# Transformer block with differential attention, gated linear recurrence and squared-ReLU MLP

A Trainium2 kernel in Tile, and a series of changes to it. Each change is traced through the code, then its result is given.

The kernel handles 512 tokens of width 1024 in float32, splitting most matmul operands into a high and a low F32R part and summing three products in PSUM. `attention` goes through 8 heads in four query blocks each: VectorE adds the Toeplitz bias tile `toep` and finds the row maximum, ScalarE takes Exp, and TensorE transposes and multiplies by the values, while a recurrent branch built by `rnn_chunk` uses a scan on VectorE. The MLP is written as a list of `Task` objects for Strassen-like products; `lay_out` gives each a start time from its `after` edges, and its results are added from PSUM into the residual tile `x2`. `InOrder` chains the instructions of VectorE, ScalarE, GpSimd and, in the MLP, TensorE in the order in which the code issues them. The framework derives the semaphores and slot waits from the tile accesses.

## The inputs

The reference program's inputs, by name, type and shape:

~~~text
x: float32 [1, 512, 1024]
norm_mix_g: float32 [1, 1024]
w_in: float32 [1, 1024, 7168]
q_norm_g: float32 [1, 64]
k_norm_g: float32 [1, 64]
lambda_q1: float32 [1, 64]
lambda_k1: float32 [1, 64]
lambda_q2: float32 [1, 64]
lambda_k2: float32 [1, 64]
subln_g: float32 [1, 128]
conv_w: float32 [1, 4, 1024]
conv_b: float32 [1, 1024]
w_rg_a: float32 [1, 8, 128, 128]
b_rg_a: float32 [1, 8, 128]
w_rg_x: float32 [1, 8, 128, 128]
b_rg_x: float32 [1, 8, 128]
lru_lambda: float32 [1, 1024]
w_proj_attn: float32 [1, 1024, 1024]
w_proj_rnn: float32 [1, 1024, 1024]
w_out: float32 [1, 1024, 1024]
norm_mlp_g: float32 [1, 1024]
w_up: float32 [1, 1024, 4096]
w_down: float32 [1, 4096, 1024]
rel_bias: float32 [32, 8]
~~~

## The kernel

This version passes the check below. Parts that the changes do not touch are left out, as marked.

~~~python
import heapq
import math
import random
from contextlib import ExitStack
import numpy as np
import concourse.bass as bass
import concourse.tile as tile
from concourse import mybir
from concourse.masks import make_identity
from concourse._compat import with_exitstack
F32 = mybir.dt.float32
F32R = mybir.dt.float32r
I32 = mybir.dt.int32
AF = mybir.ActivationFunctionType
ALU = mybir.AluOpType
AX = mybir.AxisListType
ORDER = mybir.DependencyInfo(mybir.DependencyClass.NoSync, mybir.DependencyReason.DATA)
P = 128
S = 512
DM = 1024
NT = S // P
KT = DM // P
NH = 8
DFF = 4096
EPS = 1e-6
LAMBDA_INIT = 0.8 - 0.6 * math.exp(0.0)
NBUCKET = 32
TW = 640
MASKED = -1e30
C_CW, C_CB, C_BA, C_BX, C_LM, C_QG, C_KG, C_SG, C_G1, C_G2 = 0, 32, 40, 48, 56, 64, 65, 66, 67, 75
NSM = 83
@with_exitstack
def tile_block(ctx: ExitStack, tc: tile.TileContext, x, w_in, w_rga, w_rgx, w_pa, w_pr, w_o,
               w_up, w_dn, rel_bias, smalls, lamv, onehot, out):
    nc = tc.nc
    cp = ctx.enter_context(tc.tile_pool(name="cp", bufs=1))
    dp = ctx.enter_context(tc.tile_pool(name="dp", bufs=1, space=bass.MemoryType.DRAM))
    wp = ctx.enter_context(tc.tile_pool(name="wp", bufs=3))
    hp = ctx.enter_context(tc.tile_pool(name="hp", bufs=1))
    sm = ctx.enter_context(tc.tile_pool(name="sm", bufs=4))
    sm.tile([P, 16], F32, name="apart", bufs=1)
    es_ps = ExitStack()
    def psum_pool(name):
        es_ps.close()
        return es_ps.enter_context(tc.tile_pool(name=name, bufs=1, space=bass.MemoryType.PSUM, reuse_waits="tile"))
# ... lines 46 to 48 left out
    class InOrder:
        def __init__(self, engine):
            self.engine = engine
        def __getattr__(self, op):
            f = getattr(self.engine, op)
            def go(*a, **k):
                ins = f(*a, **k)
                i = ins.ins if hasattr(ins, "ins") else ins
                if self.engine in last:
                    tc.add_manual_dep(i, last[self.engine], ORDER, reason="order")
                last[self.engine] = i.name
                return ins
            return go
    V, A, G, T = InOrder(nc.vector), InOrder(nc.scalar), InOrder(nc.gpsimd), nc.tensor
    def psum(tag):
        return pp.tile([P, 512], F32, tag=tag, name=tag, bufs=nb[tag])
    slots = [4]
    def weight_pair(shift, own=None):
        ts = [(own or wp).tile([P, 1024 + 64], F32R, tag=t, name=t, bufs=1 if own else 4) for t in ("whi", "wlo")]
        return [t[:, shift // 4:shift // 4 + 1024].rearrange("p (k c) -> p k c", k=4) for t in ts]
    class Weights:
        def __init__(self, ahead, raws):
            self.reqs, self.raw, self.units, self.shift = [], [], [], []
            self.pos, self.done, self.ahead, self.raws = 0, 0, ahead, raws
        def cols(self, w, c0, shift=0, k0=0, n=KT):
            for k0 in range(k0, k0 + n, 4):
                self.reqs.append((w[k0 // 4, c0 // 256], 4))
                self.shift.append(shift)
            return self
        def fetch(self):
            while len(self.raw) < min(len(self.reqs), len(self.units) + self.raws):
                src, a = self.reqs[len(self.raw)]
                raw = wp.tile([P, a, 1024 // a], F32, tag="wraw", name="wraw", bufs=2)
# ... lines 82 to 92 left out
            def rest():
                V.tensor_tensor(out=lo, in0=raw, in1=hi.bitcast(F32), op=ALU.subtract)
                self.raw[n] = None
                self.fetch()
# ... lines 97 to 100 left out
        def pump(self):
            if slots[0] > 0 and len(self.units) < min(len(self.reqs), self.pos + self.ahead):
                self.cast()
        def get(self):
            if len(self.units) == self.pos:
                self.cast()
            self.pos += 1
            return self.units[self.pos - 1]
        def free(self):
            slots[0] += 1
    def mm3(o, l, r, first, last):
        T.matmul(o, l[0], r[0], start=first, stop=False)
        T.matmul(o, l[0], r[1], start=False, stop=False)
        T.matmul(o, l[1], r[0], start=False, stop=last)
    def split(hi, lo, src, scale=None):
        if scale is None:
            A.copy(hi, src)
# ... lines 118 to 158 left out
    def run(g):
        for _ in g:
            pass
# ... lines 162 to 170 left out
    def chain(*gs):
        for g in gs:
            yield from g
    ident = cp.tile([P, P], F32, name="ident")
    make_identity(nc, ident)
    ones = cp.tile([P, 1], F32, name="ones")
    G.memset(ones, 1.0)
    mhalf = cp.tile([P, 16], F32, name="mhalf")
    G.memset(mhalf, -0.5)
    def rstd_of(dst, ss, n, width):
        t = sm.tile([P, width], F32, tag="ms", name="ms")
        V.tensor_scalar(out=t, in0=ss, scalar1=1.0 / n, scalar2=EPS, op0=ALU.mult, op1=ALU.add)
        G.tensor_tensor(out=dst, in0=t, in1=mhalf[:, :width], op=ALU.pow)
    class Halves:
        def __init__(self, name, skip):
            self.a = hp.tile([P, 14 * S + 16], F32R, tag="hT", name=name)[:, skip:skip + 14 * S].rearrange("p (k s) -> p k s", s=S)
            self.b = hp.tile([P, 2 * S + 48], F32R, tag="tail", name="tail")[:, :2 * S].rearrange("p (k s) -> p k s", s=S)
        def __getitem__(self, j):
            return Half(self, j)
    class Half:
        def __init__(self, both, j):
            self.both, self.j = both, j
        def __getitem__(self, at):
            k = 8 * self.j + at[1]
            return self.both.a[:, k, at[2]] if k < 14 else self.both.b[:, k - 14, at[2]]
    hT = Halves("hT", 16)
    smt = cp.tile([P, NSM], F32, name="smt")
    def h_act(k):
        return hT[0][:, k, :], hT[1][:, k, :]
    def h_tok(k, t):
        ts = slice(t * P, (t + 1) * P)
        return hT[0][:, k, ts], hT[1][:, k, ts]
    def tok_proj(bank, ws, t):
        b = bank[:, 256 * (t % 2):256 * (t % 2) + 256]
        for k in range(KT):
            w = ws[k // 4]
            mm3(b, h_tok(k, t), (w[0][:, k % 4, :], w[1][:, k % 4, :]), k == 0, k == KT - 1)
            if t == NT - 1 and k % 4 == 3:
                wa.free()
        wa.pump()
    OQ, OK_, OV, OX, OG, OGA, OGR = (j * DM for j in range(7))
# ... lines 212 to 229 left out
    for j in range(4):
        wb.cols(w_o, 256 * j, 64)
    R, aT, mT = [None] * KT, [None] * NH, [None] * KT
    tgr, tga = [None] * KT, [None] * KT
    es_act = ExitStack()
    stg = es_act.enter_context(tc.tile_pool(name="stg", bufs=1, side="right"))
    summed = [{p: dp.tile([P, 1024], F32, name=f"up{n}{p}") for p in ("M5", "M7", "M6", "M4")} for n in range(2, 8, 2)]
    def weight_sums(behind):
        t = stg.tile([P, 1024], F32, name="sum")
        G.tensor_copy(t[:, :1], behind[:, :1])
        for n in range(2, 8, 2):
            for blocks in (((0, None), (1, "M5"), (3, "M6"), (2, "M4")), ((1, None), (3, "M7"))):
                for b, p in blocks:
                    if p:
                        G.dma_start(t, w_up[n, b], accum_op=ALU.add)
                        G.dma_start(summed[n // 2 - 1][p], t)
                    else:
                        G.dma_start(t, w_up[n, b])
    es_act.enter_context(tc.tile_pool(name="pad", bufs=1, side="right")).tile([P, 24], F32, name="pad")
    actp = es_act.enter_context(tc.tile_pool(name="actp", bufs=16, side="right", reuse_waits="tile"))
    def unit(name, dt=F32R):
        return actp.tile([P, 2, S], dt, tag="unit", name=name)
    def gate_out(dst, j, ps, rb=None):
        u = unit("gate", F32)
        for c in range(2):
            src = ps[c]
            if rb is not None:
                src = u[:, c, :]
                V.tensor_tensor(out=src, in0=ps[c], in1=rb, op=ALU.mult)
            A.activation(u[:, c, :], src, AF.Tanh, scale=0.5)
            dst[2 * j + c] = u[:, c, :]
    with tc.tile_pool(name="p1", bufs=1) as p1:
        zero = p1.tile([P, 256], F32R, name="zero")
        V.memset(zero.bitcast(F32), 0.0)
        pw = psum("acc")
        I = InOrder(nc.tensor)
        for n in range(17):
            I.matmul(pw[:, :256], zero[:, :P], zero, start=True, stop=True)
        ssq = p1.tile([P, S], F32, name="ssq")
        xT = p1.tile([P, KT, S], F32, name="xT")
        hu = [p1.tile([P, KT, S], F32R, name=f"hu{z}", tag=f"hu{z}") for z in range(2)]
        raws = [[(wp if u else p1).tile([P, 4, 256], F32, name="wraw", tag="wraw", bufs=2) for u in range(2)] for z in range(2)]
        pieces = ((0, 1), (1, 2), (2, 4), (4, 6), (6, 8))
        def load_w(z, k0, k1):
            c0 = 256 * (k0 % 4)
            nc.sync.dma_start(raws[z][k0 // 4][:, k0 % 4:(k1 - 1) % 4 + 1, :],
                              w_in[k0 // 4, OGA // 256 + z][:, c0:c0 + 256 * (k1 - k0)].rearrange("p (k c) -> p k c", c=256))
        warm = cp.tile([P, 1], F32, name="warm")
# ... lines 278 to 289 left out
        for k0, k1 in pieces:
# ... lines 291 to 298 left out
            for k in range(k0, k1):
                sq = ssq if k == 0 else p1.tile([P, S], F32, tag="sq", name="sq", bufs=2)
# ... lines 301 to 315 left out
        rs = sm.tile([P, NT], F32, tag="rs4", name="rs4")
# ... lines 317 to 320 left out
        rb = p1.tile([P, S], F32, name="rb")
# ... lines 322 to 341 left out
    qg = cp.tile([P, 1], F32, name="qg")
    V.tensor_scalar(out=qg, in0=smt[:, C_QG:C_QG + 1], scalar1=0.125, scalar2=None, op0=ALU.mult)
    kg = smt[:, C_KG:C_KG + 1]
    sg = cp.tile([P, 1], F32, name="sg")
    V.tensor_scalar(out=sg, in0=smt[:, C_SG:C_SG + 1], scalar1=1.0 - LAMBDA_INIT, scalar2=None, op0=ALU.mult)
    hb = cp.tile([P, 16], F32, name="hb")
    V.tensor_scalar(out=hb, in0=smt[:, C_BA:C_BA + 16], scalar1=0.5, scalar2=None, op0=ALU.mult)
    lneg = cp.tile([P, 1], F32, name="lneg")
    sp = cp.tile([P, 2, KT], F32, name="sp")
    tdram = dp.tile([NH, TW], F32, name="tdram")
    trep = [dp.tile([1, P * TW], F32, name=f"trep{h}", tag=f"trep{h}") for h in range(NH)]
    rdram = dp.tile([NH, S], F32, name="rdram")
    es_at = ExitStack()
    wk = es_at.enter_context(tc.tile_pool(name="wk", bufs=1, reuse_waits="tile"))
    t2 = {n: wk.tile([P, 2], F32, name=n) for n in ("ls", "le")}
    t8 = [wk.tile([P, KT], F32, name=n) for n in ("ab", "e", "den", "s", "s2", "po", "tmp", "mxl")]
    wk.tile([P, 32], F32, name="apart2")
    halves = slice(0, 64), slice(64, P)
    toep = {}
    def toep_in(h):
        toep[h] = wk.tile([P, S], F32, tag="toep", name="toep", bufs=2)
        t0 = trep[h][0:1, :]
        nc.sync.dma_start(toep[h], bass.AP(tensor=t0.tensor, offset=t0.offset + 127, ap=[[TW - 1, P], [1, S]]))
    kl = [wk.tile([P, 2, S], F32R, tag=f"kl{n}", name=f"kl{n}") for n in range(3)]
# ... lines 366 to 368 left out
    PT = []
    for half in range(2):
        PT.append([wk.tile([P, 2 + 2 * half, 256], F32R, name=f"pt{half}{z}", tag=f"pt{half}{z}") for z in range(2)])
        for z in range(2):
            G.memset(PT[half][z][:, 1 + 2 * half, 0:P].bitcast(F32), 0.0)
    wk.tile([P, 16], F32, name="apart")
    def work(name):
        return wk.tile([P, S], F32, tag="pe", name=name, bufs=5)
    def bias_table():
# ... lines 378 to 383 left out
        rb = sm.tile([64, 32], F32, name="rbt", tag="rbt", bufs=1)
# ... lines 385 to 437 left out
    def qkv_pair(j, qk, v):
# ... lines 439 to 445 left out
        def normed_a(b, qn):
            n = wk.tile([P, S], F32, tag="qn", name="qn", bufs=4)
            A.activation(n, b, AF.Square)
            ss = sm.tile([P, 8], F32, tag="ss8", name="ss8")
            V.tensor_reduce(out=ss, in_=n.rearrange("p (g d) -> p g d", g=8), axis=AX.X, op=ALU.add)
            rs = sm.tile([P, 8], F32, tag="rs8", name="rs8")
# ... lines 452 to 454 left out
        def normed_b(b, n, rs):
            V.tensor_tensor(out=n.rearrange("p (g d) -> p g d", g=8), in0=b.rearrange("p (g d) -> p g d", g=8),
                            in1=rs.rearrange("p (g o) -> p g o", o=1).broadcast_to([P, 8, 64]), op=ALU.mult)
# ... lines 458 to 463 left out
            def low(dst, c):
                V.scalar_tensor_tensor(out=dst, in0=ps[halves[c], :], scalar=gsc[halves[c], :], in1=d[halves[c], c, :].bitcast(F32), op0=ALU.mult, op1=ALU.subtract)
            def high(c, rows):
                A.activation(d[rows, c, :], ps[halves[c], :], AF.Copy, scale=gsc[halves[c], :])
# ... lines 468 to 484 left out
        for o, qi, gsc in ((OK_, 1, kg), (OQ, 0, qg), (OV, None, None)):
            for t, cost in enumerate(proj(o, banks[o])):
# ... lines 487 to 490 left out
                if t % 2 == 1:
# ... lines 492 to 494 left out
                    else:
                        vt = wk.tile([P, 2, 2, 256], F32R, tag="v", name="v", bufs=4)
# ... lines 497 to 508 left out
    def attention(fills, qks, vs, pads):
        st = {}
        def place(s):
            return s // NT, s % NT
        def logits(s):
# ... lines 514 to 516 left out
            N = max(256, P * (i + 1))
            lg = [psum("at"), psum("at")]
            for c in range(2):
                for z in (1, 2):
                    T.matmul(lg[c][:, :N], qT[:, c, i * P:(i + 1) * P], qk[h % 2, z][:, c, :N], start=z == 1, stop=z == 2)
            st[s] = lg
        def soft_a(s):
            h, i = place(s)
            n = P * (i + 1)
            lg = st[s]
            nm = sm.tile([P, 2], F32, tag="nm", name="nm", bufs=8)
            pe = [work("pe") for _ in range(2)]
            for c in range(2):
                V.tensor_tensor_reduce(out=pe[c][:, :n], in0=lg[c][:, :n], in1=toep[h][:, 384 - P * i:512], scale=-1.0,
                                       scalar=3e38, op0=ALU.add, op1=ALU.min, accum_out=nm[:, c:c + 1])
            if i == 0:
                st["sums", h] = sm.tile([P, 2, NT], F32, tag="sums", name="sums", bufs=3)
            sums = st["sums", h]
            for c in range(2):
                A.activation(pe[c][:, :n], pe[c][:, :n], AF.Exp, scale=-1.0, bias=nm[:, c:c + 1], accum_out=sums[:, c, i:i + 1])
            st[s] = pe
        def soft_b(s):
            h, i = place(s)
            n = P * (i + 1)
            pe, sums = st[s], st["sums", h]
            rc = sm.tile([P, 1], F32, tag="rc", name="rc")
            V.reciprocal(rc, sums[:, 1, i:i + 1])
            r2 = sm.tile([P, 1], F32, tag="r2", name="r2")
            V.scalar_tensor_tensor(out=r2, in0=sums[:, 0, i:i + 1], scalar=lneg, in1=rc, op0=ALU.mult, op1=ALU.mult)
            V.scalar_tensor_tensor(out=pe[0][:, :n], in0=pe[1][:, :n], scalar=r2, in1=pe[0][:, :n], op0=ALU.mult, op1=ALU.add)
            st[s] = pe[0]
        def turn(s):
            i = s % NT
            tp = psum("at")
            for b in range(i + 1):
                T.transpose(out=tp[:, b * P:(b + 1) * P], in_=st[s][:, b * P:(b + 1) * P], identity=ident)
            tv = tp[:, :P * (i + 1)].rearrange("p (b q) -> p b q", b=i + 1)
            half, qs = i // 2, slice((i % 2) * P, (i % 2) * P + P)
            pt = PT[half]
            hi, lo = (pt[z][:, :i + 1, qs] for z in range(2))
            A.copy(hi, tv)
            st["low", s] = lo, tv, hi
        def turn_low(s):
            lo, tv, hi = st["low", s]
            V.tensor_tensor(out=lo, in0=tv, in1=hi.bitcast(F32), op=ALU.subtract)
        def av(s):
            h, i = place(s)
            half = i // 2
            pt = PT[half]
            if half == 0:
                st["av", h] = psum("at")
            o = st["av", h]
            for k in range(i + 1):
# ... lines 570 to 573 left out
        def post_a(h):
            o = st["av", h]
            of = wk.tile([P, S], F32, tag="of", name="of", bufs=2)
            sq = wk.tile([P, S], F32, tag="osq", name="osq")
# ... lines 578 to 580 left out
        def post_b(h):
# ... lines 582 to 586 left out
            se = sm.tile([P, NT], F32, tag="se", name="se", bufs=1)
            V.scalar_tensor_tensor(out=se, in0=s0, scalar=EPS, in1=s0, op0=ALU.mult, op1=ALU.mult)
            ms = sm.tile([P, NT], F32, tag="ms", name="ms")
            V.scalar_tensor_tensor(out=ms, in0=ps[:, :NT], scalar=1.0 / P, in1=se, op0=ALU.mult, op1=ALU.add)
            rs = sm.tile([P, NT], F32, tag="rs4", name="rs4")
            G.tensor_tensor(out=rs, in0=ms, in1=mhalf[:, :NT], op=ALU.pow)
            G.dma_start(rdram[h, :].rearrange("(p t) -> p t", p=P), rs)
        def post_c(h):
            rb_ = wk.tile([P, S], F32, tag="rb", name="rb")
            G.dma_start(rb_, rdram[h:h + 1, :].broadcast_to([P, S]))
            st["rb", h] = rb_
# ... lines 598 to 604 left out
        def at(step, f, *a):
            acts.setdefault(step, []).append((f, a))
# ... lines 607 to 642 left out
    def rnn_chunk(j, rp):
        def w2(name, dt=F32, bufs=2):
            return rp.tile([P, S], dt, tag=name, name=name, bufs=bufs)
        graw = rp.tile([P, 2, 2, P], F32, tag="graw", name="graw")
        for z, wsrc in enumerate((w_rga, w_rgx)):
            nc.sync.dma_start(graw[:, z], wsrc[2 * j:2 * j + 2].rearrange("n e f -> e n f"))
        gw = [rp.tile([P, 2, 2, P], F32R, tag=f"gw{z}", name=f"gw{z}") for z in range(2)]
# ... lines 650 to 662 left out
            def tap(n):
                sh = 3 - n
                for c in both:
                    xc = d[c]["xc"]
                    V.scalar_tensor_tensor(out=xc[:, sh:], in0=px[c][:, :S - sh], scalar=cw(n, c), in1=xc[:, sh:], op0=ALU.mult, op1=ALU.add)
            def tail():
                for c in both:
                    d[c]["x2"] = w2("xh", F32R), w2("xl", F32R)
                    split(*d[c]["x2"], d[c]["xc"])
# ... lines 672 to 684 left out
            def e():
                for c in both:
                    V.scalar_tensor_tensor(out=d[c]["q"], in0=d[c]["q"], scalar=1.0, in1=pg[c], op0=ALU.add, op1=ALU.mult)
# ... lines 688 to 702 left out
        def lru():
            def a():
                for c in both:
                    w, ae = d[c]["th"][0], d[c]["ae"]
                    V.scalar_tensor_tensor(out=w, in0=ae, scalar=1.0, in1=w, op0=ALU.add, op1=ALU.mult)
# ... lines 708 to 713 left out
            def e():
                for c in both:
                    V.scalar_tensor_tensor(out=d[c]["th"][1], in0=d[c]["th"][1], scalar=1.0, in1=d[c]["xc"], op0=ALU.add, op1=ALU.mult)
            def f():
                for c in both:
                    w = d[c]["th"][0]
                    A.activation(w, w, AF.Identity, scale=-1.0, bias=ones)
            def g():
                for c in both:
                    V.tensor_tensor(out=d[c]["th"][1], in0=d[c]["th"][1], in1=d[c]["ae"], op=ALU.mult)
            def h():
                for c in both:
                    V.tensor_tensor_scan(out=d[c]["ae"], data0=d[c]["th"][0], data1=d[c]["th"][1], initial=0.0, op0=ALU.mult, op1=ALU.add)
            def i():
                for c in both:
                    V.scalar_tensor_tensor(out=d[c]["q"], in0=d[c]["q"], scalar=0.5, in1=d[c]["ae"], op0=ALU.mult, op1=ALU.mult)
            def k():
                for c in both:
                    t = 2 * j + c
                    R[t] = rp.tile([P, 2, S], F32R, tag="R", name="R", bufs=8)
                    split(R[t][:, 0, :], R[t][:, 1, :], d[c]["q"])
            return [e, a, b, f, g, h, i, k]
        return conv, gelu, gates, lru
    def gate(dst, js):
        for j in js:
            yield from cols_proj(wa, h_act, lambda ps: gate_out(dst, j, ps), nb["at"] == 5)
    def y_attn():
        for j in range(4):
            def done(ps, j=j):
                for c in range(2):
                    d = tga[2 * j + c]
                    V.scalar_tensor_tensor(out=d, in0=d, scalar=1.0, in1=ps[c], op0=ALU.add, op1=ALU.mult)
# ... lines 746 to 792 left out
    with tc.tile_pool(name="rp", bufs=1, reuse_waits="tile") as rp:
# ... lines 794 to 838 left out
    fin = ctx.enter_context(tc.tile_pool(name="fin", bufs=1, reuse_waits="tile"))
    h2 = fin.tile([P, 16 * 1024 + 64], F32R, name="h2")
    onesr = h2[:, :1]
    h2 = h2[:, 48:48 + 16 * 1024].rearrange("p (r i f s) -> p r i f s", r=2, i=4, f=8)
    x2 = fin.tile([P, KT, S], F32, name="x2")
    for k in range(0, KT, 2):
        nc.sync.dma_start(x2[:, k:k + 2, :], x[:, k * S:(k + 2) * S].rearrange("p (k s) -> p k s", s=S))
    r2 = fin.tile([P, S], F32, name="r2")
    scratch = fin.tile([P, 4, S], F32, tag="us1", name="scratch")
# ... lines 848 to 850 left out
    def hi_part(dst, src):
        A.copy(dst[:, 0], src)
    def lo_part(dst, src):
        V.tensor_tensor(out=dst[:, 1], in0=src, in1=dst[:, 0].bitcast(F32), op=ALU.subtract)
    def sums_to(fs, a21, a11, a22, a12):
        for m, (x, y, op) in enumerate(((a21, a22, ALU.subtract), (fs[:, 0], a11, ALU.subtract), (a11, a21, ALU.subtract), (a12, fs[:, 1], ALU.add))):
            V.tensor_tensor(out=fs[:, m], in0=x, in1=y, op=op)
    def merged(j):
        def done(ps):
            q = [fin.tile([P, 2, 256], F32, tag=f"q{j % 2 * 2 + c}", name="q") for c in range(2)]
# ... lines 861 to 868 left out
            def sums():
                fs = fin.tile([P, 4, 256], F32, tag="fs", name="fs")
# ... lines 871 to 885 left out
    FORM = {"M1": 0, "M4": 1, "M2": 2, "M5": 3, "M6": 4, "M7": 5, "M3": 6}
    ACT8 = {"M1": 0, "M4": 3, "M2": 2, "M5": 4, "M6": 5, "M7": 6, "M3": 7}
    BANK = {"M2": "X", "M5": "Z", "M3": "Z"}
# ... lines 889 to 891 left out
    def products(kind, a, order=ORDER7):
        steps.extend((kind, a, p, every) for p in order)
    for d in range(4):
        if d:
            products("up", 2 * d)
        else:
            products("pl", 0, ("b0", "b2", "b1", "b3"))
        products("uq", 2 * d + 1)
        products("dn", (d, 0), ("M1",))
        steps.extend(("dn", (d, 0), p, q) for q, ps in (((0, 1), ("M2", "M5", "M6")), ((2, 3), ("M6", "M2", "M5"))) for p in ps)
        products("dn", (d, 0), ("M7", "M3", "M4"))
        products("dn", (d, 1))
    ops = list(dict.fromkeys(s[:3] for s in steps))
    number = {o: n for n, o in enumerate(ops)}
    class Task:
        def __init__(self, engine, us, go, after, land):
            self.engine, self.us, self.go, self.after, self.land = engine, us, go, list(after), us + land
            self.then, self.start, self.due, self.raw, self.frees = [], None, None, None, []
    plan = []
    def task(engine, us, go, after=(), land=None):
        t = Task(engine, us, go, [x for x in after if x is not None], AFTER.get(engine, 0.0) if land is None else land)
        for x in t.after:
            x.then.append(t)
        plan.append(t)
        return t
    def join(t, *after):
        for x in after:
            if x is not None and x not in t.after:
                t.after.append(x)
                x.then.append(t)
    LOAD, SUM, HOP, SPARE, TRIES = 4.4, 4.9, 0.06, 0.6, 400
    AFTER = {"PE": 0.17, "DVE": 0.09, "ACT": 0.09}
    dve = lambda columns: 0.08 + 0.00105 * columns
    act = lambda columns: 0.1 + 0.00085 * columns
    raw, units, quads, forms, banks = {}, {}, {}, [None] * 8, {}
    users = {}
    buffers = {"ra": [None], "rb": [None], "wraw": [None, None]}
    places = ["wp"] * 4 + ["fin"]
    def load_task(what, src):
        def go(tag):
            t = (wp if tag == "wraw" else fin).tile([P, 4, 256], F32, tag=tag, name="raw", bufs=len(buffers[tag]))
            nc.sync.dma_start(t, src.rearrange("p (k c) -> p k c", k=4))
            raw[what] = t
        t = task("SP", 0.1, go, (), LOAD)
        t.raw = what
        users[what] = [t]
        return t
    def cast_task(o, what, after):
        n = number[o]
        def go():
            place = places[n % len(places)]
            own = place == "fin"
            units[o] = weight_pair((0 if own else 64) if o[0] != "pl" else 192 if own else 0, fin if own else None)
            A.copy(units[o][0], raw[what])
# ... lines 946 to 948 left out
    def low_task(o, what, after):
        def go():
            hi, lo = units[o]
            V.tensor_tensor(out=lo, in0=raw[what], in1=hi.bitcast(F32), op=ALU.subtract)
        t = task("DVE", dve(1024), go, after)
        users[what].append(t)
        return t
    casts, lows = {}, {}
    def weight_tasks(kind, a):
        def unit(p, what, *after):
            o = kind, a, p
            casts[o] = cast_task(o, what, after)
            lows[o] = low_task(o, what, (casts[o],))
            return lows[o]
        def grow(engine, x, y, *after):
            if engine == "DVE":
                t = task("DVE", dve(1024), lambda: V.tensor_tensor(out=raw[x], in0=raw[x], in1=raw[y], op=ALU.add), after)
# ... lines 966 to 997 left out
    def begin(n):
        if forms[n] is None:
            if n % 2:
                t = fin.tile([P, 7168 + 64], F32R, tag="us1", name="us")[:, 48:48 + 7168]
            else:
                t = hp.tile([P, 7168], F32R, tag="hT", name="us")
            forms[n] = t.rearrange("p (r f h s) -> p r f h s", r=2, f=7, h=2)
    def q_tag(n, i):
        return f"q{(0, 2, 1, 3)[i] if n % 2 else i}"
    def quarter(n, i):
        if (n, i) not in quads:
            quads[n, i] = fin.tile([P, 2, 256], F32, tag=q_tag(n, i), name="q")
        return quads[n, i]
    def rest(n, m):
        if (n, "r", m) not in quads:
            quads[n, "r", m] = (fin if m else hp).tile([P, 2, 2, 256], F32, tag="fs" if m else "tail", name="fs")
        return quads[n, "r", m]
    def hi_go(n, f0, f1, src):
        def go():
            begin(n)
            hi_part(forms[n][:, :, f0:f1], src())
        return go
    def lo_go(n, f0, f1, src):
        return lambda: lo_part(forms[n][:, :, f0:f1], src())
    def squared(q, src):
        A.activation(q, src, AF.Relu)
        A.activation(q, q, AF.Square)
    held = {}
    def first_use(tag, t):
        join(t, *held.get(tag, ()))
        held[tag] = []
    def form_tasks(n, f0, f1, src, after, *tags):
        w = f1 - f0
        h = task("ACT", act(512 * w), hi_go(n, f0, f1, src), after)
        l = task("DVE", dve(512 * w), lo_go(n, f0, f1, src), (h,))
        for tag in tags:
            held.setdefault(tag, []).extend((h, l))
        for f in range(f0, f1):
            made[n, f] = h, l
        if n >= 2:
            join(h, last_of_chunk[n // 2 - 1])
        if n == 1:
            join(h, norm_split)
        return h, l
    def total_task(n, m, *after):
        def go():
            q = [quarter(n, i) for i in range(4)]
            fs = [rest(n, k) for k in range(m // 2 + 1)]
            x, y, op = ((0, 2, ALU.subtract), (None, 1, ALU.subtract), (1, 0, ALU.subtract), (3, None, ALU.add))[m]
            f = fs[0][:, 0 if m == 1 else 1]
            V.tensor_tensor(out=fs[m // 2][:, m % 2], in0=f if x is None else q[x], in1=f if y is None else q[y], op=op)
        t = task("DVE", dve(512), go, after)
        tag = "fs" if m >= 2 else "tail"
        if m % 2 == 0:
            first_use(tag, t)
        held.setdefault(tag, []).append(t)
        if m == 3:
            held["tail"].append(t)
        for i in ((0, 2), (1,), (1, 0), (3,))[m]:
            held[q_tag(n, i)].append(t)
        return t
    def totals(n, q0, q1, q2, q3):
        t0 = total_task(n, 0, q0, q2)
        t1 = total_task(n, 1, t0, q1)
        t2 = total_task(n, 2, q0, q1)
        t3 = total_task(n, 3, t1, q3, t2)
        if n % 2:
            for f in (4, 3):
                form_tasks(n, f, f + 1, lambda f=f: rest(n, 0)[:, f - 3:f - 2], (t1 if f == 4 else t0,), "tail")
        else:
            form_tasks(n, 3, 5, lambda: rest(n, 0), (t0, t1), "tail")
        form_tasks(n, 5, 7, lambda: rest(n, 1), (t2, t3), "fs")
    def up_posts(n, a, p, pe, state):
        bank = lambda: banks["uq" if n % 2 else "up", a, BANK.get(p, "Y")]
        if p in ("M1", "M5", "M6"):
            i = {"M1": 1, "M5": 2, "M6": 3}[p]
            t = task("ACT", act(512), lambda: A.copy(quarter(n, i), two(bank())), (pe,))
            first_use(q_tag(n, i), t)
            state[i] = t
            return [t]
        if p == "M4":
            t = task("ACT", 0.1 + 2 * act(512), lambda: squared(quarter(n, 0), two(bank())), (pe,))
            first_use(q_tag(n, 0), t)
            held[q_tag(n, 0)].append(t)
            totals(n, t, state[1], state[2], state[3])
            return [t]
        i, f = {"M2": (1, 0), "M7": (2, 1), "M3": (3, 2)}[p]
        def go():
            q = quarter(n, i)
            if p == "M7":
                V.tensor_tensor(out=q, in0=q, in1=two(bank()), op=ALU.subtract)
            else:
                V.tensor_tensor(out=q, in0=two(bank()), in1=q, op=ALU.add if p == "M2" else ALU.subtract)
        t = task("DVE", dve(512), go, (pe, state[i]))
        s = task("ACT", 0.1 + 2 * act(512), lambda: squared(quarter(n, i), quarter(n, i)), (t,))
        held[q_tag(n, i)].append(s)
        state[i] = s
        form_tasks(n, f, f + 1, lambda: one(quarter(n, i)), (s,), q_tag(n, i))
        return [t]
    def plain_posts(n, c, u, pe, state):
        out = []
        for i, b in zip(((1, 0), (3, 2))[c], range(2)):
            def go(i=i, b=b):
                squared(quarter(n, i)[:, u], banks["pl", n, c, u][:, 256 * b:256 * b + 256])
            t = task("ACT", 0.1 + 2 * act(256), go, (pe,))
            if u == 0:
                first_use(q_tag(n, i), t)
            held[q_tag(n, i)].append(t)
            if u == 1:
                join(t, state[i])
            state[i] = t
            out.append(t)
            if u == 1 and i:
                form_tasks(n, (0, 0, 1, 2)[i], (0, 1, 2, 3)[i], lambda i=i: one(quarter(n, i)), (t,), q_tag(n, i))
        if c == u == 1:
            totals(n, *(state[i] for i in range(4)))
        return out
    DOWN = {"M1": (0, 0, 1), "M2": (0, 0, 1), "M6": (1, 0, -1), "M5": (1, 1, 1), "M7": (1, 1, -1), "M3": (1, 0, 1), "M4": (0, 1, 1)}
    scale_tasks = {}
    def down_posts(a, p, pe, us):
        ch, m = a
        c, h, sign = DOWN[p]
        t0, s = 4 * m + 2 * c, slice(256 * h, 256 * h + 256)
        def place():
            return x2[:, t0 + us.start:t0 + us.stop, s]
        def go():
            ps = banks["dn", a, BANK.get(p, "Y")]
            b = ps[us.start][:, :256].rearrange("p (o s) -> p o s", o=1) if isinstance(ps, tuple) else two(ps)[:, us]
            o = place()
            if sign < 0:
                V.tensor_tensor(out=o, in0=o, in1=b, op=ALU.subtract)
            else:
                V.tensor_tensor(out=o, in0=b, in1=o, op=ALU.add)
        w = us.stop - us.start
        t = task("DVE", dve(256 * w), go, [pe] + [scale_tasks[x] for x in range(t0 + us.start, t0 + us.stop)] * (ch == 0))
        for x in range(us.start, us.stop):
            done_at.setdefault((t0 + x, h), []).append(t)
        if ch == 3 and p in ("M2", "M7", "M3", "M4"):
            def scaled():
                o = place()
                V.tensor_tensor(out=o, in0=o, in1=r2[:, s].rearrange("p (o s) -> p o s", o=1).broadcast_to([P, w, 256]), op=ALU.mult)
                nc.sync.dma_start(out[(t0 + us.start) * P:(t0 + us.stop) * P, s].rearrange("(u p) s -> p u s", p=P), o)
            k = task("DVE", dve(256 * w), scaled, (turned,))
            for x in range(us.start, us.stop):
                join(k, *done_at[t0 + x, h])
            k.land += 3.0
        return [t]
    done_at = {}
    s2 = hp.tile([P, 2, S], F32R, tag="tail", name="s2")
    I = InOrder(nc.tensor)
# ... lines 1148 to 1180 left out
    for n in range(n_ready[0]):
        casts[ops[n]].start = -20.0
        if n < n_ready[0] - 1:
            lows[ops[n]].start = -20.0
    owing.pop(0)()
    while late:
        late.pop(0)()
    sum3 = task("DVE", 4 * dve(256), owing.pop(0))
    high3 = task("ACT", act(1024), lambda: late.pop(0)(), (sum3,))
    low3 = task("DVE", dve(1024), lambda: late.pop(0)(), (high3,))
    held["q2"], held["q3"], held["fs"] = [sum3], [sum3], [sum3, high3, low3]
    norm_high = task("ACT", act(512), lambda: A.copy(s2[:, 0], ssq))
    norm_split = task("DVE", dve(512), lambda: V.tensor_tensor(out=s2[:, 1], in0=ssq, in1=s2[:, 0].bitcast(F32), op=ALU.subtract), (norm_high,))
    turned = None
    last_of_chunk, pe, queue, seq = {}, None, {}, []
    free_at = {}
    state = {}
    def bank_task(key, us, go, after, fresh):
        if fresh:
            seq.append(key)
            if len(seq) > 8:
                after = list(after) + queue[seq[-9]]
        else:
            after = list(after) + queue.get(key, [])
        return task("PE", us, go, after)
    def norm_go():
        ps = banks["norm"] = psum("acc")
        for z in range(2):
            I.matmul(ps, onesr.broadcast_to([P, P]), s2[:, z], start=z == 0, stop=z == 1)
    STEADY = [("up", 2 * d, "M1") for d in range(1, 4)] + [("dn", (d, 1), "M1") for d in range(4)]
    def product_go(o, pairs, u, fresh):
        kind, a, p = o
        b, f = (kind, a, BANK.get(p, "Y")), FORM[p]
        split_y = kind == "dn" and a[0] == 3 and b[2] == "Y"
        def go():
            if fresh:
                banks[b] = (*banks.get(b, ()), psum("acc")) if split_y else psum("acc")
            hi, lo = units[o]
            if fresh and o in STEADY and u.start == 0:
                first = banks[b][0] if split_y else banks[b]
                x = forms[2 * a[0]][:, 0, f] if kind == "dn" else h2[:, 0, 0, 0:2]
                I.matmul(first[:, :384], hi[:, 0, :P], x.rearrange("p h s -> p (h s)")[:, :384], start=True, stop=True)
            for v in range(u.start, u.stop):
                d = banks[b][v][:, :256] if split_y else banks[b][:, 256 * v:256 * v + 256]
                for z, i in enumerate(pairs):
                    for e, (l, r) in enumerate(((hi, 0), (hi, 1), (lo, 0))):
                        act = h2[:, r, i, ACT8[p]] if kind != "dn" else forms[2 * a[0] + i // 2][:, r, f, i % 2]
                        I.matmul(d, l[:, i, P * v:P * v + P], act, start=fresh and z == e == 0 and (v == 0 or split_y),
                                 stop=i == 3 and e == 2, skip_group_check=True)
        return go
    def plain_go(o, half):
        kind, a, p = o
        oc, kc = int(p[1]) % 2, int(p[1]) // 2
        def go():
            hi, lo = units[o]
            if kc == half == 0:
                for u in range(2):
                    banks[kind, a, oc, u] = psum("acc")
            for m in range(4 * half, 4 * half + 4):
                u, i = (m // 4, m % 4) if kc else (m % 2, m // 2)
                for e, (l, r) in enumerate(((hi, 0), (hi, 1), (lo, 0))):
                    I.matmul(banks[kind, a, oc, u], l[:, i, P * u:P * u + P], h2[:, r, i, 2 * kc:2 * kc + 2], start=kc == i == e == 0, stop=kc == 1 and i == 3 and e == 2)
        return go
    for kind, a, p, pairs in steps:
        o = kind, a, p
        if kind == "pl":
            oc, kc = int(p[1]) % 2, int(p[1]) // 2
            for half in range(2):
                pe = task("PE", 2.73, plain_go(o, half), (pe, lows[o]))
                if kc == half == 0:
                    seq.extend((kind, a, oc, u) for u in range(2))
                if kc:
                    queue[kind, a, oc, half] = plain_posts(a, oc, half, pe, state)
            if p == "b3":
                pe = task("PE", 0.46, norm_go, (pe, norm_split))
                seq.append("norm")
                turn = task("DVE", dve(512), lambda: V.tensor_scalar(out=r2, in0=banks["norm"], scalar1=1.0 / DM, scalar2=EPS, op0=ALU.mult, op1=ALU.add), (pe,))
                queue["norm"] = [turn]
                for t in range(KT):
                    scale_tasks[t] = task("DVE", dve(512), lambda t=t: V.tensor_tensor(out=x2[:, t, :], in0=x2[:, t, :], in1=r2, op=ALU.mult), (turn,))
                turned = task("DVE", 3.35, lambda: V.reciprocal(r2, r2), scale_tasks.values())
                held["tail"] = [pe]
            free_at[o] = pe
            continue
        if (kind, a) not in state:
            state[kind, a] = {}
        b = kind, a, BANK.get(p, "Y")
        split_y = kind == "dn" and a[0] == 3 and b[2] == "Y"
        fresh = b not in queue
        after = [lows[o]]
        if kind == "dn":
            after += [x for i in pairs for x in made[2 * a[0] + i // 2, FORM[p]]]
        elif a == 1 and p in ("M5", "M6", "M7", "M3"):
            after.append(low3)
        end = 3 in pairs
        posts = []
        for u in (slice(0, 1), slice(1, 2)) if split_y else (slice(0, 2),):
            key = (*b, u.start) if split_y else b
            pe = bank_task(key, 2.73 * len(pairs) / 4 * (u.stop - u.start) / 2 + 0.17 * (fresh and o in STEADY and u.start == 0), product_go(o, pairs, u, fresh), [pe, *after], fresh)
            if end:
                now = down_posts(a, p, pe, u) if kind == "dn" else up_posts(a, a, p, pe, state[kind, a])
                queue[key] = now
                posts += now
            else:
                queue[key] = []
        queue[b] = posts
        if end:
            free_at[o] = pe
        if kind == "dn" and a[1] == 1:
            last_of_chunk[a[0]] = pe
    for n, o in enumerate(ops):
        if n >= len(places):
            join(casts[o], free_at[ops[n - len(places)]])
        if n:
            join(casts[o], casts[ops[n - 1]])
    clk = 0.0
    for t in plan:
        if t.engine == "PE":
            t.ideal = clk
            clk += t.us
    began = [t for t in plan if t.start is not None]
    begun = {t: t.start for t in began}
    first_held = {g: list(h) for g, h in buffers.items()}
    def hop(x, t):
        return HOP + (SPARE if t.engine == "PE" else 0.0) if x.engine != t.engine else x.us - x.land if x.engine == "PE" else 0.0
    def set_due():
        left = {t: len(t.then) for t in plan}
        for t in plan:
            t.due = t.ideal if t.engine == "PE" else 2e3
        todo = [t for t in plan if not t.then]
        while todo:
            t = todo.pop()
            for x in t.after:
                x.due = min(x.due, t.due - x.land - hop(x, t))
                left[x] -= 1
                if not left[x]:
                    todo.append(x)
    def lay_out(rank):
        for t in plan:
            t.start = begun.get(t)
        held_by = {g: list(h) for g, h in first_held.items()}
        free = {"PE": 0.0, "DVE": 7.1, "ACT": 5.6, "POOL": 0.0, "SP": 0.0}
        left = {t: sum(x.start is None for x in t.after) for t in plan}
        coming, ready = [], {e: [] for e in free}
        tags = {}
        open_users = {w: sum(x.start is None for x in u) for w, u in users.items()}
        raw_free = {}
        def comes(t):
            heapq.heappush(coming, (max([x.start + x.land + hop(x, t) for x in t.after], default=0.0), t.id))
        for t in plan:
            if t.start is None and not left[t]:
                comes(t)
        now = 0.0
        todo = len(plan) - len(began)
        while todo:
            while coming and coming[0][0] <= now + 1e-9:
                t = plan[heapq.heappop(coming)[1]]
                heapq.heappush(ready[t.engine], (rank[t.id], t.id))
            for e in free:
                if free[e] > now + 1e-9 or not ready[e]:
                    continue
                t = plan[ready[e][0][1]]
                if t.raw:
                    can = [g for g, h in held_by.items() if h[0] is None or not open_users[h[0]] and raw_free.get(h[0], -1.0) <= now + 1e-9]
                    if not can:
                        continue
                    tags[t] = min(can, key=lambda g: raw_free.get(held_by[g][0], -1.0))
                    held_by[tags[t]] = held_by[tags[t]][1:] + [t.raw]
                heapq.heappop(ready[e])
                t.start = now
                free[e] = now + t.us
                todo -= 1
                for w in t.uses:
# ... lines 1354 to 1396 left out
def kernel(**inputs):
# ... lines 1398 to 1401 left out
    smalls = np.concatenate([
        pt(g["conv_w"][0]), pt(g["conv_b"]), pt(g["b_rg_a"].reshape(1, DM)), pt(g["b_rg_x"].reshape(1, DM)), pt(g["lru_lambda"]),
        np.tile(g["q_norm_g"][0], 2).reshape(P, 1), np.tile(g["k_norm_g"][0], 2).reshape(P, 1), g["subln_g"][0].reshape(P, 1), pt(g["norm_mix_g"]), pt(g["norm_mlp_g"])], axis=1)
# ... lines 1405 to 1413 left out
    for name, a in ins.items():
        a = np.ascontiguousarray(a)
        arrays[f"in_{name}_dram"] = a
        args.append(nc.dram_tensor(f"in_{name}_dram", a.shape, mybir.dt.from_np(a.dtype), kind="ExternalInput").ap())
    args.append(nc.dram_tensor("out_0_dram", (DM, S), F32, kind="ExternalOutput").ap())
# ... lines 1419 to 1423 left out
~~~

## The check

Each version is built for the chip and then run in the instruction-level simulator with its race detector on. The run must end, and the outputs must be finite and agree with the reference within bounds. A version can fail by a data race (a PSUM bank conflict among them), a semaphore race, a deadlock, NaN or inf, wrong values, a read of memory that it has not written, or a refusal by the build. The simulator fills memory that was never written with NaN and refuses most reads of bytes that still belong to an earlier tile. Tile gives a tile its slot at its first write; tiles of one tag take their slots in the order in which the code first writes them, while other ready work may be reordered; a deadlock over slots is found when the kernel is built.

## Change 1, to the kernel above

~~~diff
--- before.py
+++ after.py
@@ -1253,6 +1253,7 @@
                     queue[kind, a, oc, half] = plain_posts(a, oc, half, pe, state)
             if p == "b3":
                 pe = task("PE", 0.46, norm_go, (pe, norm_split))
+                pe.label = "norm"
                 seq.append("norm")
                 turn = task("DVE", dve(512), lambda: V.tensor_scalar(out=r2, in0=banks["norm"], scalar1=1.0 / DM, scalar2=EPS, op0=ALU.mult, op1=ALU.add), (pe,))
                 queue["norm"] = [turn]
@@ -1276,8 +1277,9 @@
         posts = []
         for u in (slice(0, 1), slice(1, 2)) if split_y else (slice(0, 2),):
             key = (*b, u.start) if split_y else b
-            pe = bank_task(key, 2.73 * len(pairs) / 4 * (u.stop - u.start) / 2 + 0.17 * (fresh and o in STEADY and u.start == 0), product_go(o, pairs, u, fresh), [pe, *after], fresh)
-            if end:
+            pe = bank_task(key, 2.73 * len(pairs) / 4 * (u.stop - u.start) / 2, product_go(o, pairs, u, fresh), [pe, *after], fresh)
+            pe.label = (o, pairs, u.start)
+            if split_y or end:
                 now = down_posts(a, p, pe, u) if kind == "dn" else up_posts(a, a, p, pe, state[kind, a])
                 queue[key] = now
                 posts += now
~~~

The change labels PE tasks, drops the 0.17 term from the cost given to `bank_task`, and calls `down_posts` or `up_posts` when `split_y or end` holds instead of `end` alone. Two things are to be checked: whether every later matmul into `banks[b]` waits for the posts held in `queue[key]`, and whether `down_posts` adds each product to `x2` exactly once, after all its `pairs` have accumulated.

In `bank_task` a matmul that is not fresh takes `after = list(after) + queue.get(key, [])`, and `queue[key] = now` stores the tasks that read the bank. A later product under the same `key` therefore follows those reads. The 0.17 was only a planned cost, and `label` is an attribute on a plain `Task`. The first place holds.

For d = 3 the steps of `a` = (3, 0) list M6 twice, with pairs (0, 1) and then (2, 3). M6 has no entry in `BANK`, so its bank is "Y" and `split_y` is true. The first M6 step has no 3 in `pairs`, so `end` is false, yet `split_y or end` calls `down_posts`. `DOWN` gives M6 (1, 0, -1), which subtracts the bank from `x2[:, 2:4, 0:256]`, one `u` at a time. The bank then holds M1 plus half of M6.

The second M6 step accumulates pairs 2 and 3 without `start`, and its posts subtract the whole bank. M1 and that half of M6 are subtracted twice, so this part of `x2` goes wrong into `out`.

Verdict: it gives wrong values.

Result: the version gave wrong values.

~~~text
output 0 (1, 512, 1024): relative error 1.876e-01 (under 2e-2 is asked for); farthest at (0, 120, 432): -2.10471773147583 for 2.2252438068389893
~~~

## Change 2, to the kernel above

~~~diff
--- before.py
+++ after.py
@@ -524,16 +524,18 @@
             h, i = place(s)
             n = P * (i + 1)
             lg = st[s]
-            nm = sm.tile([P, 2], F32, tag="nm", name="nm", bufs=8)
+            mx = sm.tile([P, 2], F32, tag="mx", name="mx")
             pe = [work("pe") for _ in range(2)]
             for c in range(2):
-                V.tensor_tensor_reduce(out=pe[c][:, :n], in0=lg[c][:, :n], in1=toep[h][:, 384 - P * i:512], scale=-1.0,
-                                       scalar=3e38, op0=ALU.add, op1=ALU.min, accum_out=nm[:, c:c + 1])
+                V.tensor_tensor_reduce(out=pe[c][:, :n], in0=lg[c][:, :n], in1=toep[h][:, 384 - P * i:512], scale=1.0,
+                                       scalar=-3e38, op0=ALU.add, op1=ALU.max, accum_out=mx[:, c:c + 1])
+            nm = sm.tile([P, 2], F32, tag="nm", name="nm")
+            V.tensor_scalar(out=nm, in0=mx, scalar1=-1.0, scalar2=None, op0=ALU.mult)
             if i == 0:
                 st["sums", h] = sm.tile([P, 2, NT], F32, tag="sums", name="sums", bufs=3)
             sums = st["sums", h]
             for c in range(2):
-                A.activation(pe[c][:, :n], pe[c][:, :n], AF.Exp, scale=-1.0, bias=nm[:, c:c + 1], accum_out=sums[:, c, i:i + 1])
+                A.activation(pe[c][:, :n], pe[c][:, :n], AF.Exp, bias=nm[:, c:c + 1], accum_out=sums[:, c, i:i + 1])
             st[s] = pe
         def soft_b(s):
             h, i = place(s)
@@ -1247,12 +1249,14 @@
             oc, kc = int(p[1]) % 2, int(p[1]) // 2
             for half in range(2):
                 pe = task("PE", 2.73, plain_go(o, half), (pe, lows[o]))
+                pe.label = o
                 if kc == half == 0:
                     seq.extend((kind, a, oc, u) for u in range(2))
                 if kc:
                     queue[kind, a, oc, half] = plain_posts(a, oc, half, pe, state)
             if p == "b3":
                 pe = task("PE", 0.46, norm_go, (pe, norm_split))
+                pe.label = "norm"
                 seq.append("norm")
                 turn = task("DVE", dve(512), lambda: V.tensor_scalar(out=r2, in0=banks["norm"], scalar1=1.0 / DM, scalar2=EPS, op0=ALU.mult, op1=ALU.add), (pe,))
                 queue["norm"] = [turn]
~~~

The change makes `soft_a` take a row maximum into `mx`, negate it into `nm`, and run Exp without `scale=-1.0`; it also labels some PE tasks. Two things are to be checked: whether `pe` and `nm` carry signs that make Exp see each logit minus its row maximum, and whether the default four slots of `mx` and `nm` are released in time under the fixed V and A orders.

With `scale=1.0` and `op0=ALU.add` the reduce stores logit plus `toep` in `pe`, and `ALU.max` from -3e38 leaves the row maximum in `mx`. `V.tensor_scalar` multiplies it by -1.0 into `nm`. The Trainium skill's page on ScalarE gives an ACTIVATE as func(scale * in + bias), so Exp without a scale sees each logit minus its row maximum, never above 0. The read of `mx` on the engine that wrote it is a tracked read-after-write, for which the framework makes the wait.

`sm` has `bufs=4`. All accessors of an `mx` tile are V instructions of one `soft_a` call, so V has passed them when the fourth call after it writes that slot. An `nm` tile is read by two Exps on A, issued in the same call that wrote it. The write that reuses its slot thus waits only for instructions traced earlier, and V and A keep traced order, so no circle closes. Before and after the change, V's first writes of `pe` wait for Exps of earlier calls anyway, since tag `pe` has five slots and each call takes two. Space is unchanged: eight [P, 2] slots before, four plus four now. The labels are attributes on `Task` objects.

Verdict: it passes the check.

Result: the version passed the check.

## Change 3, to the kernel above

~~~diff
--- before.py
+++ after.py
@@ -533,7 +533,7 @@
                 st["sums", h] = sm.tile([P, 2, NT], F32, tag="sums", name="sums", bufs=3)
             sums = st["sums", h]
             for c in range(2):
-                A.activation(pe[c][:, :n], pe[c][:, :n], AF.Exp, scale=-1.0, bias=nm[:, c:c + 1], accum_out=sums[:, c, i:i + 1])
+                A.activation(pe[c][:, :n], pe[c][:, :n], AF.Exp, bias=nm[:, c:c + 1], accum_out=sums[:, c, i:i + 1])
             st[s] = pe
         def soft_b(s):
             h, i = place(s)
~~~

The change removes `scale=-1.0` from the Exp activation in `soft_a` and leaves the `tensor_tensor_reduce` before it as it was. Two things are to be checked: whether the sign of the values stored in `pe` matches the sign with which Exp now reads them, and whether `nm` bounds the exponent so that `sums` and the reciprocal `rc` hold the finite softmax terms.

`tensor_tensor_reduce` still has `scale=-1.0`, so `pe` receives -(logit + `toep`), and `ALU.min` from 3e38 leaves minus the row maximum in `nm`. The Trainium skill's page on ScalarE gives an ACTIVATE as func(scale * in + bias). Without the scale, Exp reads -(logit + `toep`) minus the maximum. The stored sign and the sign read disagree.

`toep_in` steps `TW - 1` per partition from offset 127, so `toep[h][p, s]` is table entry 127 + s - p. With the slice from `384 - P * i` this is entry 511 + key - query. Keys after the query, in the diagonal block, fall above entry 511, and `MASKED = -1e30` is the kernel's bias for such pairs. There `pe` holds +1e30.

The minimum passes over these entries, so `nm` stays at minus an ordinary logit and cannot cancel 1e30. Exp overflows float32 and writes infinity into `pe`, already at i = 0 in every row but the last. `accum_out` carries it into `sums`; `rc` becomes 0, and `r2` becomes infinity times 0.

Verdict: it produces NaN or inf.

Result: the version produced NaN or inf.

~~~text
NonfiniteError: dt.float32@pe_962_set:[[512, 128], [1, 128]]_acted has 8128 nonfinite elements, 49.609375%
~~~

## Change 4, on top of change 2

~~~diff
--- before.py
+++ after.py
@@ -921,7 +921,7 @@
             if x is not None and x not in t.after:
                 t.after.append(x)
                 x.then.append(t)
-    LOAD, SUM, HOP, SPARE, TRIES = 4.4, 4.9, 0.06, 0.6, 400
+    LOAD, SUM, HOP, TRIES = 4.4, 4.9, 0.06, 400
     AFTER = {"PE": 0.17, "DVE": 0.09, "ACT": 0.09}
     dve = lambda columns: 0.08 + 0.00105 * columns
     act = lambda columns: 0.1 + 0.00085 * columns
@@ -1062,7 +1062,7 @@
         t0 = total_task(n, 0, q0, q2)
         t1 = total_task(n, 1, t0, q1)
         t2 = total_task(n, 2, q0, q1)
-        t3 = total_task(n, 3, t1, q3, t2)
+        t3 = total_task(n, 3, t1, q3)
         if n % 2:
             for f in (4, 3):
                 form_tasks(n, f, f + 1, lambda f=f: rest(n, 0)[:, f - 3:f - 2], (t1 if f == 4 else t0,), "tail")
@@ -1209,19 +1209,16 @@
         ps = banks["norm"] = psum("acc")
         for z in range(2):
             I.matmul(ps, onesr.broadcast_to([P, P]), s2[:, z], start=z == 0, stop=z == 1)
-    STEADY = [("up", 2 * d, "M1") for d in range(1, 4)] + [("dn", (d, 1), "M1") for d in range(4)]
     def product_go(o, pairs, u, fresh):
         kind, a, p = o
         b, f = (kind, a, BANK.get(p, "Y")), FORM[p]
         split_y = kind == "dn" and a[0] == 3 and b[2] == "Y"
         def go():
-            if fresh:
-                banks[b] = (*banks.get(b, ()), psum("acc")) if split_y else psum("acc")
+            if b not in banks:
+                banks[b] = (psum("acc"), psum("acc")) if split_y else psum("acc")
             hi, lo = units[o]
-            if fresh and o in STEADY and u.start == 0:
-                first = banks[b][0] if split_y else banks[b]
-                x = forms[2 * a[0]][:, 0, f] if kind == "dn" else h2[:, 0, 0, 0:2]
-                I.matmul(first[:, :384], hi[:, 0, :P], x.rearrange("p h s -> p (h s)")[:, :384], start=True, stop=True)
+            if kind == "dn" and a[1] == 0 and p == "M1" and u.start == 0:
+                I.matmul((banks[b][0] if split_y else banks[b])[:, :64], hi[:, 0, :P], forms[2 * a[0]][:, 0, f, 0, :64], start=True, stop=True)
             for v in range(u.start, u.stop):
                 d = banks[b][v][:, :256] if split_y else banks[b][:, 256 * v:256 * v + 256]
                 for z, i in enumerate(pairs):
@@ -1280,8 +1277,9 @@
         posts = []
         for u in (slice(0, 1), slice(1, 2)) if split_y else (slice(0, 2),):
             key = (*b, u.start) if split_y else b
-            pe = bank_task(key, 2.73 * len(pairs) / 4 * (u.stop - u.start) / 2 + 0.17 * (fresh and o in STEADY and u.start == 0), product_go(o, pairs, u, fresh), [pe, *after], fresh)
-            if end:
+            pe = bank_task(key, 2.73 * len(pairs) / 4 * (u.stop - u.start) / 2, product_go(o, pairs, u, fresh), [pe, *after], fresh)
+            pe.label = (o, pairs, u.start)
+            if split_y or end:
                 now = down_posts(a, p, pe, u) if kind == "dn" else up_posts(a, a, p, pe, state[kind, a])
                 queue[key] = now
                 posts += now
@@ -1295,8 +1293,6 @@
     for n, o in enumerate(ops):
         if n >= len(places):
             join(casts[o], free_at[ops[n - len(places)]])
-        if n:
-            join(casts[o], casts[ops[n - 1]])
     clk = 0.0
     for t in plan:
         if t.engine == "PE":
@@ -1306,7 +1302,7 @@
     begun = {t: t.start for t in began}
     first_held = {g: list(h) for g, h in buffers.items()}
     def hop(x, t):
-        return HOP + (SPARE if t.engine == "PE" else 0.0) if x.engine != t.engine else x.us - x.land if x.engine == "PE" else 0.0
+        return HOP if x.engine != t.engine else x.us - x.land if x.engine == "PE" else 0.0
     def set_due():
         left = {t: len(t.then) for t in plan}
         for t in plan:
@@ -1323,7 +1319,7 @@
         for t in plan:
             t.start = begun.get(t)
         held_by = {g: list(h) for g, h in first_held.items()}
-        free = {"PE": 0.0, "DVE": 7.1, "ACT": 5.6, "POOL": 0.0, "SP": 0.0}
+        free = {"PE": 0.0, "DVE": 3.0, "ACT": 3.0, "POOL": 0.0, "SP": 0.0}
         left = {t: sum(x.start is None for x in t.after) for t in plan}
         coming, ready = [], {e: [] for e in free}
         tags = {}
~~~

The change alters the scheduling constants, drops the `t2` and cast-to-cast dependencies, replaces the `STEADY` warm-up matmuls, allocates split banks together, and calls posts when `split_y or end` holds. Two things are to be checked: whether `t3` can write `fs` only after the earlier readers that `first_use` joins to `t2`, and whether `down_posts` applies each product to `x2` once, after all its `pairs`.

`total_task` calls `first_use` only when `m % 2 == 0`, so `held["fs"]` is joined to `t2`. `t3` writes the same `fs` tile but now lists only `t1` and `q3`; the edge to the earlier readers through `t2` is gone. That fault bears on slots, not on sums. Tag `fs` has one slot and V keeps its order, so a `t3` laid out before an earlier reader on V would wait for a slot which that reader must release, and the build would stop. Any other layout leaves `fs` right.

The second place fails under every layout. For `a` = (3, 0), M6 appears with pairs (0, 1) and then (2, 3); its bank is "Y", so `split_y` is true. At the first step `end` is false, yet `split_y or end` calls `down_posts`, which by (1, 0, -1) subtracts M1 plus half of M6 from `x2[:, 2:4, 0:256]`.

The second step accumulates the remaining pairs without `start` and subtracts the whole bank. M1 and that half of M6 are taken away twice, and `scaled` sends the result to `out`.

Verdict: it gives wrong values.

Result: the version gave wrong values.

~~~text
output 0 (1, 512, 1024): relative error 1.876e-01 (under 2e-2 is asked for); farthest at (0, 120, 432): -2.10471773147583 for 2.2252416610717773
~~~
